# A change to a kernel

A Trainium2 kernel in Tile for eight cores. Each change is traced through the code before it is run; then its result is given, and at the end why.

## The inputs

From the reference program:

~~~python
D_MODEL = 1024
BATCH = 1
SEQ = 512
DEPTH = 1
CTX_LEN = 256
GRID_W = 64
CONV_W = 1024
CONV_K = 31
LRU_W = 1024
LRU_HEADS = 16
LRU_HD = LRU_W // LRU_HEADS
LRU_CONV_K = 4
LRU_PAD = ((LRU_CONV_K - 1) // 2, LRU_CONV_K // 2)
LRU_C = 8.0
FFN_W = 2560
FFN_K = 3
N_MOD = 6
EPS = 1e-6
IN_W = 2 * CONV_W + 2 * LRU_W + 2 * D_MODEL
SPLIT_IN = (2 * CONV_W, 2 * CONV_W + LRU_W, 2 * CONV_W + 2 * LRU_W)
kernel_name = 'hybrid_conformer_rglru_prefix_dit'
_drawn_inputs = setup_float32
def setup_float32(seed: int = 0) -> dict:
    key = jax.random.key(0)
    ks = jax.random.split(key, 32)
    def nrm(k, shape, scale):
        return jax.random.normal(k, shape, jnp.float32) * scale
    def gain(k, shape):
        return 1.0 + 0.05 * jax.random.normal(k, shape, jnp.float32)
    u = jax.random.uniform(ks[21], (DEPTH, 2, LRU_W), jnp.float32, minval=0.9, maxval=0.999)
    a = u ** (1.0 / LRU_C)
    lam = jnp.log(a) - jnp.log1p(-a)
    return {
        'x': nrm(ks[0], (BATCH, SEQ, D_MODEL), 1.0),
        'c': nrm(ks[1], (BATCH, D_MODEL), 1.0),
        'ctx': nrm(ks[2], (BATCH, CTX_LEN, D_MODEL), 1.0),
        'c_ctx': nrm(ks[3], (D_MODEL,), 1.0),
        'w_ada': nrm(ks[4], (DEPTH, D_MODEL, N_MOD * D_MODEL), 0.5 * D_MODEL ** -0.5),
        'b_ada': nrm(ks[5], (DEPTH, N_MOD * D_MODEL), 0.02),
        'g_pre_mix': gain(ks[6], (DEPTH, D_MODEL)),
        'g_post_mix': gain(ks[7], (DEPTH, D_MODEL)),
        'g_pre_ffn': gain(ks[8], (DEPTH, D_MODEL)),
        'g_post_ffn': gain(ks[9], (DEPTH, D_MODEL)),
        'w_in': nrm(ks[10], (DEPTH, D_MODEL, IN_W), D_MODEL ** -0.5),
        'dw_conv': nrm(ks[11], (DEPTH, CONV_K, CONV_W), CONV_K ** -0.5),
        'ln_conv_g': gain(ks[12], (DEPTH, CONV_W)),
        'ln_conv_b': nrm(ks[13], (DEPTH, CONV_W), 0.02),
        'w_proj_conv': nrm(ks[14], (DEPTH, CONV_W, D_MODEL), CONV_W ** -0.5),
        'lru_conv_w': nrm(ks[15], (DEPTH, LRU_CONV_K, LRU_W), LRU_CONV_K ** -0.5),
        'lru_conv_b': nrm(ks[16], (DEPTH, LRU_W), 0.02),
        'w_rgate': nrm(ks[17], (DEPTH, 2, LRU_HEADS, LRU_HD, LRU_HD), LRU_HD ** -0.5),
        'b_rgate': nrm(ks[18], (DEPTH, 2, LRU_W), 0.02),
        'w_igate': nrm(ks[19], (DEPTH, 2, LRU_HEADS, LRU_HD, LRU_HD), LRU_HD ** -0.5),
        'b_igate': nrm(ks[20], (DEPTH, 2, LRU_W), 0.02),
        'lru_lambda': lam,
        'w_proj_lru': nrm(ks[22], (DEPTH, LRU_W, D_MODEL), LRU_W ** -0.5),
        'w_out': nrm(ks[23], (DEPTH, D_MODEL, D_MODEL), D_MODEL ** -0.5),
        'w_up': nrm(ks[24], (DEPTH, D_MODEL, 2 * FFN_W), D_MODEL ** -0.5),
        'dw_ffn': nrm(ks[25], (DEPTH, FFN_K, FFN_K, 2 * FFN_W), 1.0 / FFN_K),
        'w_down': nrm(ks[26], (DEPTH, FFN_W, D_MODEL), FFN_W ** -0.5),
    }
def setup_float32(seed=0):
    import zlib
    import numpy as np
    out = dict(_drawn_inputs(seed))
    spreads = {}
    factors = {'g_pre_mix': 3.248,
     'g_post_mix': 3.648,
     'g_pre_ffn': 2.975,
     'g_post_ffn': 3.782,
     'ln_conv_g': 24.687,
     'ln_conv_b': 59.267,
     'lru_conv_b': 2.753,
     'b_rgate': 26.615,
     'b_igate': 23.385}
    for name, (base, spread) in spreads.items():
        noise = np.random.default_rng([zlib.crc32(name.encode()), seed]).standard_normal(out[name].shape)
        drawn = base * np.exp(spread * noise) if base else spread * noise
        out[name] = __import__('jax').numpy.asarray(drawn.astype(out[name].dtype))
    for name, factor in factors.items():
        out[name] = (out[name] * factor).astype(out[name].dtype)
    return out
def setup_inputs():
    return {k: jnp.asarray(v).astype(jnp.bfloat16) for k, v in setup_float32(0).items()}
~~~

## The kernel

This version passes the check below.

~~~python
from concourse import mybir
import concourse.bass as bass
from concourse.libnrt import PhysicalAddress
from concourse.replica_groups import get_dma_mask_from_physical, logical_to_physical_core_id
BF = mybir.dt.bfloat16
F32 = mybir.dt.float32
A = mybir.AluOpType
F = mybir.ActivationFunctionType
EPS = 1e-6
CORES = ("core_a", "core_b", "hbm")
def input_shard_spec():
    return {
        "x": (None, CORES, None),
        "ctx": (None, CORES, None),
        "dw_conv": (None, None, CORES),
        "lru_conv_w": (None, None, CORES),
        "lru_conv_b": (None, CORES),
        "b_rgate": (None, None, CORES),
        "b_igate": (None, None, CORES),
        "lru_lambda": (None, None, CORES),
        "w_rgate": (None, None, CORES, None, None),
        "w_igate": (None, None, CORES, None, None),
    }
def kernel(tc, ins, outs):
    nc = tc.nc
    sp, act, dve, pool, pe = nc.sync, nc.scalar, nc.vector, nc.gpsimd, nc.tensor
    ins = {k: v[(slice(None),) * len(v.shape)] for k, v in ins.items()}
    pid = sp.partition_id()
    out = outs[0]
    w_in, w_ada, w_up, w_down = ins["w_in"][0], ins["w_ada"][0], ins["w_up"][0], ins["w_down"][0]
    def after(inst, first):
        tc.add_manual_dep(inst.ins, first.ins.name,
                          mybir.DependencyInfo(mybir.DependencyClass.Sync, mybir.DependencyReason.DATA),
                          reason="keep the DMA queues free for an exchange")
        return inst
    with tc.sbuf_pool(name="sb", bufs=1) as P, tc.sbuf_pool(name="ov", bufs=1) as OV, \
            tc.psum_pool(name="ps", bufs=2) as PS, tc.manual_schedule():
        def T(name, shape, dt=BF):
            return P.tile(shape, dt, name=name)
        def O(name, shape, off, dt=BF):
            return OV.tile(shape, dt, name=name, offset=off)
        def bank(name, dt=F32, tag="A", n=512):
            return PS.tile([128, n], dt, name=name, tag=tag, bufs={"A": 3, "B": 2, "S": 1}[tag])
        mods1 = T("mods1", [128, 8, 4], F32)
        mods2 = T("mods2", [128, 8, 4], F32)
        hfa = T("hfa", [128, 4, 8, 2, 96])
        hf = [hfa[:, i] for i in range(4)]
        uT = T("uT", [128, 8, 64])
        bT = T("bT", [128, 8, 64])
        mgT = T("mgT", [128, 8, 2, 64])
        h2f = [T(f"h2f{i}", [128, 8, 2, 64]) for i in range(4)]
        aT = [T("aT0", [128, 8, 64]), T("aT1", [128, 8, 64]), T("aT2", [64, 8, 64])]
        shared = [mods1, mods2, uT, bT, mgT, hfa] + h2f + aT
        wa1 = T("wa1", [128, 8, 256])
        wa2 = T("wa2", [128, 8, 512])
        wi = O("wi", [128, 4, 8, 128], 75264)
        wmg = O("wmg", [128, 8, 256], 83456)
        gw = T("gw", [128, 4, 128])
        wpl = O("wpl", [128, 8, 1024], 0)
        wpc = O("wpc", [128, 8, 1024], 16384)
        wo = O("wo", [128, 8, 1024], 32768)
        rowsc = T("rowsc", [16, 128])
        rowsa = T("rowsa", [56, 128])
        rowsb = T("rowsb", [24, 128])
        rows1 = T("rows1", [42, 128])
        rows3 = T("rows3", [9, 640])
        xo = T("xo", [96, 1024])
        ident = T("ident", [128, 128])
        identf = T("identf", [128, 128], F32)
        sel = T("sel", [128, 128], F32)
        onesm = T("onesm", [128, 128])
        one64 = T("one64", [128, 64])
        epst = T("epst", [128, 1], F32)
        dumm = T("dumm", [128, 1], F32)
        def kp(ap):
            return ap.rearrange("(k p) c -> p k c", p=128)
        act.dma_start(out=xo[0:64, :], in_=ins["x"][0])
        act.dma_start(out=xo[64:96, :], in_=ins["ctx"][0])
        sp.dma_start(out=rowsc[0:8, :], in_=ins["c"].rearrange("b (k p) -> (b k) p", p=128))
        sp.dma_start(out=wa1[:], in_=kp(w_ada[:, bass.ds(pid * 256, 256)]))
        def load_in(slot, col, k0=0, k1=8):
            return sp.dma_start(out=wi[:, slot, k0:k1], in_=kp(w_in[k0 * 128:k1 * 128, bass.ds(pid * 128 + col, 128)]))
        pool.memset(identf[:], 1.0)
        pool.affine_select(out=identf[:], in_=identf[:], compare_op=A.is_equal, fill=0.0, base=0,
                           pattern=[[-1, 128]], channel_multiplier=1)
        dve.memset(epst[:], EPS)
        act.activation(dumm[:], epst[:], F.Tanh)
        dve.tensor_copy(ident[:], identf[:])
        pool.dma_start(out=rowsc[8:16, :], in_=ins["c_ctx"].rearrange("(k p) -> k p", p=128))
        with tc.collective(replica_groups=[list(range(8))], shared_outs=[t[:] for t in shared], sems=20) as cc:
            def gather(i, dst, src, pat):
                cc.remote_dma_broadcast_einops(dst, src, remote_sem=cc.sems[i], repeat=pat)
                cc.wait_inc(cc.sems[i], 16, acquire=[dst])
            def alltoall(i, dst, src, pat):
                cc.remote_dma_broadcast_einops(dst, src, remote_sem=cc.sems[i], rearrange=pat)
                cc.wait_inc(cc.sems[i], 16, acquire=[dst])
            pool.dma_start(out=rowsa[0:8, :], in_=ins["g_pre_mix"].rearrange("b (k p) -> (b k) p", p=128))
            pool.dma_start(out=rowsa[8:56, :], in_=ins["b_ada"][0].rearrange("(k p) -> k p", p=128))
            pool.dma_start(out=rows1[31:35, :], in_=ins["lru_conv_w"][0])
            pool.dma_start(out=rows1[35:36, :], in_=ins["lru_conv_b"])
            pool.dma_start(out=rows1[36:38, :], in_=ins["b_rgate"][0])
            pool.dma_start(out=rows1[38:40, :], in_=ins["b_igate"][0])
            pool.dma_start(out=rows1[40:42, :], in_=ins["lru_lambda"][0])
            pool.dma_start(out=rows1[0:31, :], in_=ins["dw_conv"][0])
            sg = T("sg", [16, 128])
            srow = T("srow", [16, 128])
            sT = T("sT", [128, 16])
            act.activation(sg[:], rowsc[:], F.Tanh, scale=0.5)
            sr = dve.scalar_tensor_tensor(srow[:], sg[:], 1.0, rowsc[:], A.add, A.mult)
            after(load_in(0, 2048), sr)
            ssa = T("ssa", [96, 2], F32)
            rs = T("rs", [96, 1], F32)
            junk = T("junk", [96, 512])
            junkd = T("junkd", [96, 512])
            xn = T("xn", [96, 1024])
            dve.scalar_tensor_tensor(junk[:], xo[:, 0:512], 1.0, xo[:, 0:512], A.mult, A.mult,
                                     accum_out=ssa[:, 0:1])
            ps = bank("ps_s", BF, n=1024)
            pe.transpose(ps[:, 0:16], srow[:], ident[0:16, 0:16])
            dve.tensor_scalar(sT[:], ps[:, 0:16], 0.5, None, A.mult)
            sTv = sT[:].rearrange("p (v k) -> p v k", v=2)
            pr2 = T("pr2", [128, 56], F32)
            act.activation(dumm[:], epst[:], F.Sqrt)
            dve.scalar_tensor_tensor(junkd[:], xo[:, 512:1024], 1.0, xo[:, 512:1024], A.mult, A.mult,
                                     accum_out=ssa[:, 1:2])
            dve.tensor_tensor(rs[:], ssa[:, 0:1], ssa[:, 1:2], A.add)
            act.activation(rs[:], rs[:], F.Sqrt, bias=epst[0:96, :], scale=1.0 / 1024)
            dve.reciprocal(rs[:], rs[:])
            dve.tensor_scalar(xn[:], xo[:], rs[:], None, A.mult)
            m1s = T("m1s", [128, 4], F32)
            ps = bank("ps_m1")
            for t in range(2):
                for k in range(8):
                    pe.matmul(ps[:, 2 * t:2 * t + 2], wa1[:, k, t * 128:t * 128 + 128], sTv[:, :, k],
                              start=(k == 0), stop=(k == 7))
            m1l = act.copy(m1s[:], ps[:, 0:4])
            gather(0, mods1[:], m1s[:], "R p f -> S p R f")
            after(load_in(2, 1024), m1l)
            load_in(1, 0, 0, 4)
            ps = bank("ps_r2", BF, tag="S", n=1024)
            pe.transpose(ps[:, 0:56], rowsa[:], ident[0:56, 0:56])
            dve.tensor_copy(pr2[:], ps[:, 0:56])
            psx = [bank("ps_xl", BF, n=1024), bank("ps_xc", BF, n=1024)]
            for v, (a, n) in enumerate(((0, 64), (64, 32))):
                for k in range(8):
                    pe.transpose(psx[v][:, k * n:k * n + n], xn[a:a + n, k * 128:k * 128 + 128], ident[a:a + n, a:a + n])
            xoT = T("xoT", [128, 8, 64])
            pso = bank("ps_xo", BF, n=1024)
            for k in range(8):
                pe.transpose(pso[:, k * 64:k * 64 + 64], xo[0:64, k * 128:k * 128 + 128], ident[0:64, 0:64])
            def warm(n, tag="B"):
                ps = bank("ps_warm", tag=tag, n=1024 if tag == "B" else 512)
                for _ in range(n):
                    pe.matmul(ps[:, 0:512], ident[:], wa1[:, 0:2].rearrange("p k c -> p (k c)"), start=True, stop=True)
            warm(4)
            mv = mods1[:].rearrange("p r (t v) -> p (r t) v", v=2)
            shv = T("shv", [128, 8, 2], F32)
            gsc = T("gsc", [128, 8, 2], F32)
            def both(ap):
                return ap.unsqueeze(2).broadcast_to([128, 8, 2])
            dve.scalar_tensor_tensor(gsc[:], mv[:, 8:16], 1.0, both(pr2[:, 16:24]), A.add, A.add)
            dve.tensor_tensor(gsc[:], gsc[:], both(pr2[:, 0:8]), A.mult)
            dve.tensor_tensor(shv[:], mv[:, 0:8], both(pr2[:, 8:16]), A.add)
            hown = [T(f"hown{i}", [128, 2, 96]) for i in range(4)]
            for i in range(4):
                for k in (2 * i, 2 * i + 1):
                    act.activation(hown[i][:, k % 2, 64:96], psx[1][:, k * 32:k * 32 + 32], F.Identity,
                                   scale=gsc[:, k, 1:2], bias=shv[:, k, 1:2])
                    hl = dve.tensor_scalar(hown[i][:, k % 2, 0:64], psx[0][:, k * 64:k * 64 + 64],
                                           gsc[:, k, 0:1], shv[:, k, 0:1], A.mult, A.add)
                gather((1, 2, 16, 17)[i], hf[i].rearrange("p r k t -> p r (k t)"),
                       hown[i][:].rearrange("p k t -> p (k t)"), "R p f -> S p R f")
            dve.memset(gw[:], 0.0)
            lnr = T("lnr", [128, 1024])
            dve.memset(lnr[:], 0.0)
            pr1 = T("pr1", [128, 42], F32)
            ps = bank("ps_r1", BF, tag="S", n=1024)
            pe.transpose(ps[:, 0:42], rows1[:], ident[0:42, 0:42])
            dve.tensor_copy(pr1[:], ps[:, 0:42])
            hw = T("hw", [128, 31], F32)
            dve.tensor_scalar(hw[:], pr1[:, 0:31], 0.5, None, A.mult)
            dconv = T("dconv", [128, 29, 128])
            idb = ident[:].unsqueeze(1)
            for d0, d1, src in ((25, 29, pr1[:, 31:35]), (0, 25, hw[:, 6:31])):
                pool.tensor_tensor(dconv[:, d0:d1, :], idb.broadcast_to([128, d1 - d0, 128]),
                                   src.unsqueeze(2).broadcast_to([128, d1 - d0, 128]), A.mult)
            for h in range(2):
                dve.tensor_tensor(sel[:, h * 64:h * 64 + 64], identf[:, 0:64], identf[:, 64:128], A.add)
            dve.tensor_scalar(sel[:], sel[:], 1.0 / 1024, None, A.mult)
            dve.memset(onesm[:], 1.0 / 1024)
            dve.memset(one64[:], 1.0)
            mrow = T("mrow", [128, 64])
            dve.memset(mrow[:], 0.0)
            dve.memset(mrow[0:2, :], 0.5)
            xrl = T("xrl", [128, 515])
            xrc = T("xrc", [128, 259])
            vsp = T("vsp", [128, 542])
            for t, n in ((xrl, 512), (xrc, 256)):
                dve.memset(t[:, 0:1], 0.0)
                dve.memset(t[:, n + 1:n + 3], 0.0)
            dve.memset(vsp[:, 0:15], 0.0)
            dve.memset(vsp[:, 527:542], 0.0)
            for h in range(2):
                for g, nm in enumerate(("w_rgate", "w_igate")):
                    d = sp.dma_start(out=gw[h * 64:h * 64 + 64, 2 * g:2 * g + 2, h * 64:h * 64 + 64],
                                     in_=ins[nm][0, :, h].rearrange("d i j -> i d j"))
                    if h == g == 0:
                        after(d, hl)
            load_in(1, 0, 4, 8)
            load_in(3, 3072)
            sp.dma_start(out=lnr[0:1, :], in_=ins["ln_conv_g"])
            sp.dma_start(out=lnr[1:2, :], in_=ins["ln_conv_b"])
            for r0, nm in ((0, "g_pre_ffn"), (8, "g_post_mix"), (16, "g_post_ffn")):
                sp.dma_start(out=rowsb[r0:r0 + 8, :], in_=ins[nm].rearrange("b (k p) -> (b k) p", p=128))
            sp.dma_start(out=wmg[:], in_=kp(w_in[:, bass.ds(pid * 256 + 4096, 256)]))
            def load_sq(dst, name, k0, k1):
                return sp.dma_start(out=dst[:, k0:k1], in_=kp(ins[name][0, k0 * 128:k1 * 128]))
            for (a, b) in ((0, 4), (4, 8)):
                load_sq(wpl, "w_proj_lru", a, b)
            dwf = ins["dw_ffn"][0].rearrange("a b c -> (a b) c")
            sp.dma_start(out=rows3[:, 0:256], in_=dwf[:, bass.ds(pid * 320 + 64, 256)])
            sp.dma_start(out=rows3[:, 256:320], in_=dwf[:, bass.ds(pid * 320, 64)])
            sp.dma_start(out=rows3[:, 320:640], in_=dwf[:, bass.ds(pid * 320 + 2560, 320)])
            load_sq(wpc, "w_proj_conv", 0, 4)
            sp.dma_start(out=wa2[:], in_=kp(w_ada[:, bass.ds(pid * 512 + 2048, 512)]))
            warm(4)
            dve.tensor_copy(xoT[:].rearrange("p k t -> p (k t)"), pso[:, 0:512])
            sp8 = T("sp8", [128, 2], F32)
            p4 = T("p4", [128, 2], F32)
            n4 = T("n4", [128, 2], F32)
            hb = T("hb", [128, 4], F32)
            act.activation(sp8[:], pr1[:, 40:42], F.Softplus, scale=-1.0)
            dve.tensor_scalar(p4[:], sp8[:], 4.0, None, A.mult)
            dve.tensor_scalar(n4[:], sp8[:], -4.0, None, A.mult)
            dve.tensor_scalar(hb[:], pr1[:, 36:40], 0.5, None, A.mult)
            act.activation(dumm[:], epst[:], F.Exp)
            def hlat(k):
                return hf[k // 2][:, :, k % 2, 0:64]
            def proj(ps_ap, w_of_k, rhs_of_k):
                for k in range(8):
                    pe.matmul(ps_ap, w_of_k(k), rhs_of_k(k), start=(k == 0), stop=(k == 7))
            xf = T("xf", [128, 1024])
            sgg = T("sgg", [128, 512])
            def hctx(k):
                return hf[k // 2][:, :, k % 2, 64:96]
            psr, psg, psv = bank("ps_xrl"), bank("ps_g"), bank("ps_v")
            psrc = bank("ps_xrc", tag="B", n=1024)
            def part(ps_ap, slot, rhs, i):
                for k in (2 * i, 2 * i + 1):
                    pe.matmul(ps_ap, wi[:, slot, k, :], rhs(k), start=(k == 0), stop=(k == 7))
            for i in range(4):
                part(psrc[:, 0:256], 0, hctx, i)
                part(psr[:], 0, hlat, i)
                if i < 3:
                    part(psg[:], 2, hlat, i)
            xcf = T("xcf", [128, 256], F32)
            act.copy(xrc[:, 1:257], psrc[:, 0:256])
            act.copy(xrl[:, 1:513], psr[:])
            act.activation(xcf[:], psrc[:, 0:256], F.Identity, scale=pr1[:, 32:33], bias=pr1[:, 35:36])
            part(psg[:], 2, hlat, 3)
            for j, o in ((0, (xcf[:],)), (2, (xcf[:],)), (3, (xf[:, 0:256], xf[:, 768:1024]))):
                for d in o:
                    dve.scalar_tensor_tensor(d, xrc[:, j:j + 256], pr1[:, 31 + j:32 + j], xcf[:], A.mult, A.add)
            ps = bank("ps_cl", tag="B", n=1024)
            for j in range(4):
                pe.matmul(ps[:, 0:512], dconv[:, 25 + j, :], xrl[:, j:j + 512], start=(j == 0), stop=(j == 3))
            act.activation(xf[:, 256:768], ps[:, 0:512], F.Identity, bias=pr1[:, 35:36])
            act.activation(sgg[:], psg[:], F.Tanh, scale=0.5)
            rr = [O(f"rr{d}", [128, 768], 49152 + d * 3072, F32) for d in range(2)]
            aa = [O(f"aa{d}", [128, 768], 55296 + d * 3072, F32) for d in range(2)]
            th = [O(f"th{d}", [128, 768], 61440 + d * 1536) for d in range(2)]
            e2 = [T(f"e2{d}", [128, 768], BF) for d in range(2)]
            ww = [O(f"ww{d}", [128, 768], 64512 + d * 1536) for d in range(2)]
            ii = [O(f"ii{d}", [128, 768], 67584 + d * 1536) for d in range(2)]
            hh = [O(f"hh{d}", [128, 768], 70656 + d * 1536) for d in range(2)]
            def gate(d, g, dst):
                pg = bank(f"ps_g{d}{g}", tag="B", n=1024)
                w = gw[:, 2 * g + d, :]
                if d == 0:
                    pe.matmul(pg[:, 512:1024], w, xf[:, 256:768], start=True, stop=True)
                    pe.matmul(pg[:, 256:512], w, xf[:, 0:256], start=True, stop=True)
                    src = pg[:, 256:1024]
                else:
                    pe.matmul(pg[:, 0:512], w, xf[:, 256:768], start=True, stop=True)
                    pe.matmul(pg[:, 512:768], w, xf[:, 768:1024], start=True, stop=True)
                    src = pg[:, 0:768]
                act.activation(dst[:], src, F.Tanh, scale=0.5, bias=hb[:, 2 * g + d:2 * g + d + 1])
            proj(psv[:], lambda k: wi[:, 1, k, :], hlat)
            dve.scalar_tensor_tensor(vsp[:, 15:527], sgg[:], 1.0, psv[:], A.add, A.mult)
            xv = [xf[:, 0:768], xf[:, 256:1024]]
            us = T("us", [128, 512])
            psc = bank("ps_conv")
            cpart = T("cpart", [128, 512], F32)
            def dtaps(a, b):
                for j in range(a, b):
                    if j == 0:
                        dve.tensor_scalar(cpart[:], vsp[:, 0:512], hw[:, 0:1], None, A.mult)
                    else:
                        dve.scalar_tensor_tensor(cpart[:], vsp[:, j:j + 512], hw[:, j:j + 1], cpart[:], A.mult, A.add)
            dtaps(0, 2)
            def taps(a, b):
                for j in range(a, b):
                    pe.matmul(psc[:], dconv[:, j - 6, :], vsp[:, j:j + 512], start=(j == 6), stop=(j == 30))
            for d in range(2):
                gate(d, 0, rr[d])
                if d == 0:
                    gate(d, 1, ii[d])
                    taps(6, 10)
                else:
                    taps(10, 13)
                    gate(d, 1, ii[d])
                    taps(13, 22)
                    pr3 = T("pr3", [128, 24], F32)
                    ps3 = bank("ps_r3", BF, tag="S", n=1024)
                    pe.transpose(ps3[:, 0:24], rowsb[:], ident[0:24, 0:24])
                    gb5 = T("gb5", [128, 8], F32)
                    ps5 = bank("ps_g5")
                    for k in range(8):
                        pe.matmul(ps5[:, k:k + 1], lnr[:, k * 128:k * 128 + 128], ident[:, 0:1], start=True, stop=True)
                    taps(22, 31)
                act.activation(aa[d][:], rr[d][:], F.Exp, scale=n4[:, d:d + 1], bias=n4[:, d:d + 1])
                pool.tensor_tensor(e2[d][:], aa[d][:], aa[d][:], A.mult)
                act.activation(th[d][:], rr[d][:], F.Tanh, scale=p4[:, d:d + 1], bias=p4[:, d:d + 1])
                dve.scalar_tensor_tensor(ii[d][:], ii[d][:], 1.0, xv[d], A.add, A.mult)
                dtaps(2 + 2 * d, 4 + 2 * d)
                dve.scalar_tensor_tensor(ww[d][:], e2[d][:], 1.0, th[d][:], A.add, A.mult)
                if d == 1:
                    dve.tensor_copy(pr3[:], ps3[:, 0:24])
                    dve.tensor_scalar(gb5[:], ps5[:, 0:8], 0.5, None, A.mult)
                    ucp = dve.tensor_tensor(us[:], cpart[:], psc[:], A.add)
                    alltoall(3, uT[:], us[:].rearrange("p (s t) -> p s t", s=8), "R p S t -> S p R t")
            dg5 = O("dg5", [128, 8, 128], 87552)
            pool.tensor_tensor(dg5[:], idb.broadcast_to([128, 8, 128]),
                               gb5[:].unsqueeze(2).broadcast_to([128, 8, 128]), A.mult)
            act.activation(dumm[:], epst[:], F.Sqrt)
            for d in range(2):
                act.activation(ww[d][:], ww[d][:], F.Sqrt, scale=0.25)
            after(load_sq(wpc, "w_proj_conv", 4, 8), ucp)
            def load_wo(a, b):
                return sp.dma_start(out=wo[:, :, a:b], in_=kp(ins["w_out"][0][:, a:b]))
            load_wo(0, 512)
            load_wo(512, 768)
            psgt = bank("ps_gt")
            proj(psgt[:], lambda k: wi[:, 3, k, :], hlat)
            gl = T("gl", [128, 512])
            sq = T("sq", [128, 512])
            act.activation(sq[:], uT[:].rearrange("p k t -> p (k t)"), F.Square)
            act.activation(gl[:], psgt[:], F.Gelu_apprx_tanh)
            act.activation(dumm[:], epst[:], F.Sqrt)
            def scan(d, first):
                if first:
                    dve.tensor_tensor(ii[d][:], ii[d][:], ww[d][:], A.mult)
                elif d == 0:
                    dve.tensor_tensor_scan(hh[d][:], aa[d][:], ii[d][:], 0.0, A.mult, A.add)
                else:
                    dve.tensor_tensor_scan(hh[d][:, ::-1], aa[d][:, ::-1], ii[d][:, ::-1], 0.0, A.mult, A.add)
            scan(0, True)
            scan(0, False)
            scan(1, True)
            def bc_t(ap):
                return ap.unsqueeze(2).broadcast_to([128, ap.shape[1], 64])
            def bc_k(ap, n=8):
                return ap.unsqueeze(1).broadcast_to([128, n, 64])
            mgs = T("mgs", [128, 8, 2, 64])
            psm = [bank(f"ps_mg{t}") for t in range(2)]
            def mgate(t, a, b):
                for k in range(a, b):
                    pe.matmul(psm[t][:], wmg[:, k, t * 128:t * 128 + 128], hlat(k), start=(k == 0), stop=(k == 7))
            mgate(0, 0, 3)
            psl = bank("ps_ln", tag="S")
            for k in range(8):
                pe.matmul(psl[:, 0:64], onesm[:], uT[:, k, :], start=(k == 0), stop=(k == 7))
            for k in range(8):
                pe.matmul(psl[:, 64:128], onesm[:], sq[:, k * 64:k * 64 + 64], start=(k == 0), stop=(k == 7))
            mgate(0, 3, 8)
            mgate(1, 0, 2)
            mu = T("mu", [128, 64], F32)
            var = T("var", [128, 64], F32)
            std = T("std", [128, 64], F32)
            rstd = T("rstd", [128, 64])
            dve.tensor_copy(mu[:], psl[:, 0:64])
            dve.tensor_tensor(var[:], mu[:], mu[:], A.mult)
            dve.tensor_tensor(var[:], psl[:, 64:128], var[:], A.subtract)
            dve.tensor_scalar(var[:], var[:], 0.0, None, A.max)
            act.activation(std[:], var[:], F.Sqrt, bias=epst[:])
            act.activation(dumm[:], epst[:], F.Tanh)
            ug = T("ug", [128, 8, 64])
            lth = T("lth", [128, 8, 64])
            ca = T("ca", [128, 8, 64])
            with nc.allow_low_precision(reason="a normaliser rounded once"):
                dve.reciprocal(rstd[:], std[:])
            dve.tensor_tensor(ug[:], uT[:], bc_k(rstd[:]), A.mult)
            mrl = dve.scalar_tensor_tensor(mrow[0:1, :], mu[0:1, :], -0.5, rstd[0:1, :], A.mult, A.mult)
            scan(1, False)
            psw = [bank(f"ps_w{i}", tag="B", n=1024) for i in range(2)]
            for k in range(8):
                o = psw[k // 4][:, k % 4 * 64:k % 4 * 64 + 64]
                pe.matmul(o, dg5[:, k, :], ug[:, k, :], start=True, stop=False)
                pe.matmul(o, lnr[:, k * 128:k * 128 + 128], mrow[:], start=False, stop=True)
            mgate(1, 2, 8)
            m2s = T("m2s", [128, 4], F32)
            ps = bank("ps_m2", tag="S")
            for t in range(4):
                for k in range(8):
                    pe.matmul(ps[:, t:t + 1], wa2[:, k, t * 128:t * 128 + 128], sTv[:, 0:1, k],
                              start=(k == 0), stop=(k == 7))
            for i in range(2):
                s, w = slice(4 * i, 4 * i + 4), psw[i][:, 0:256].rearrange("p (k t) -> p k t", k=4)
                act.activation(lth[:, s], w, F.Tanh)
                dve.scalar_tensor_tensor(ca[:, s], lth[:, s], 1.0, w, A.add, A.mult)
            bs = T("bs", [128, 512])
            dve.tensor_tensor(bs[:], hh[0][:, 256:768], hh[1][:, 0:512], A.add)
            bm = dve.tensor_tensor(bs[:], bs[:], gl[:], A.mult)
            alltoall(4, bT[:], bs[:].rearrange("p (s t) -> p s t", s=8), "R p S t -> S p R t")
            for t in range(2):
                mgl = act.activation(mgs[:, :, t, :], psm[t][:].rearrange("p (s t) -> p s t", s=8), F.Tanh, scale=0.5)
            act.copy(m2s[:], ps[:, 0:4])
            gather(6, mods2[:], m2s[:], "R p f -> S p R f")
            alltoall(5, mgT[:].rearrange("p r a t -> p r (a t)"), mgs[:].rearrange("p s a t -> p s (a t)"), "R p S t -> S p R t")
            act.activation(dumm[:], epst[:], F.Sqrt)
            after(load_wo(768, 1024), bm)
            tga = mgT[:, 0:4].rearrange("p r a t -> p (r a) t")
            tgb = mgT[:, 4:8].rearrange("p r a t -> p (r a) t")
            def square(ps_ap, w, src, js=range(8), ks=range(8)):
                for k in ks:
                    for n, j in enumerate(js):
                        pe.matmul(ps_ap[:, n * 64:n * 64 + 64], w[:, k, j * 128:j * 128 + 128], src[:, k, :],
                                  start=(k == 0 and n == 0), stop=(k == 7 and n == len(js) - 1))
            m2v = mods2[:].rearrange("p r t -> p (r t)")
            gg1 = T("gg1", [128, 8], F32)
            gsc2 = T("gsc2", [128, 8], F32)
            sh2 = T("sh2", [128, 8])
            gg2 = T("gg2", [128, 8])
            dve.tensor_tensor(gg1[:], m2v[:, 0:8], pr2[:, 24:32], A.add)
            dve.scalar_tensor_tensor(gg1[:], gg1[:], 0.5, pr3[:, 8:16], A.mult, A.mult)
            dve.scalar_tensor_tensor(gsc2[:], m2v[:, 16:24], 1.0, pr2[:, 40:48], A.add, A.add)
            dve.tensor_tensor(gsc2[:], gsc2[:], pr3[:, 0:8], A.mult)
            dve.tensor_tensor(sh2[:], m2v[:, 8:16], pr2[:, 32:40], A.add)
            dve.tensor_tensor(gg2[:], m2v[:, 24:32], pr2[:, 48:56], A.add)
            dve.tensor_tensor(gg2[:], gg2[:], pr3[:, 16:24], A.mult)
            def di(t):
                return {4: 0, 0: 9, 1: 18}[t]
            prf = T("prf", [128, 5, 9], F32)
            ps = bank("ps_rf", BF, tag="S", n=1024)
            for t in range(5):
                pe.transpose(ps[:, t * 16:t * 16 + 9], rows3[:, t * 128:t * 128 + 128], ident[0:9, 0:9])
            dve.tensor_copy(prf[:], ps[:, 0:80].rearrange("p (t j) -> p t j", t=5)[:, :, 0:9])
            dff = O("dff", [128, 27, 128], 75264)
            zp = [O(f"zp{t}", [128, 10, 66], 59392 + t * 1344) for t in range(4)] + [T("zp4", [128, 10, 66])]
            for t in (2, 3, 4, 0, 1):
                pool.memset(zp[t][:], 0.0)
            for t in (4, 0, 1):
                pool.tensor_tensor(dff[:, di(t):di(t) + 9, :], idb.broadcast_to([128, 9, 128]),
                                   prf[:, t].unsqueeze(2).broadcast_to([128, 9, 128]), A.mult)
            dg = O("dg", [128, 8, 128], 87552)
            pool.tensor_tensor(dg[:], idb.broadcast_to([128, 8, 128]), gg2[:].unsqueeze(2).broadcast_to([128, 8, 128]), A.mult)
            psa = bank("ps_ya")
            square(psa, wpc, ca)
            ma = T("ma", [128, 8, 64])
            dve.scalar_tensor_tensor(ma[:], tga, 1.0, psa[:].rearrange("p (k t) -> p k t", k=8), A.add, A.mult)
            mm = T("mm", [128, 8, 64])
            for i, (a, b) in enumerate(((0, 4), (4, 8))):
                s = slice(a, b)
                psb = bank(f"ps_yb{i}")
                square(psb, wpl, bT, range(a, b))
                dve.scalar_tensor_tensor(mm[:, s], tgb[:, s], 1.0,
                                         psb[:, 0:(b - a) * 64].rearrange("p (k t) -> p k t", k=b - a), A.add, A.mult)
                dve.tensor_tensor(mm[:, s], mm[:, s], ma[:, s], A.add)
            psy = [bank("ps_y0"), bank("ps_y1")]
            for i in range(2):
                for q in range(2):
                    square(psy[q], wo, mm, range(4 * q, 4 * q + 4), range(4 * i, 4 * i + 4))
            onepart = [slice(0, 4), slice(4, 8)]
            def rstd_of(name, sqt, scale):
                p = bank(name + "_p", tag="S")
                for k in range(8):
                    pe.matmul(p[:, 0:64], onesm[:], sqt[:, k, :], start=(k == 0), stop=(k == 7))
                s = T(name + "_s", [128, 64], F32)
                r = T(name + "_r", [128, 64])
                act.activation(s[:], p[:, 0:64], F.Sqrt, bias=epst[:], scale=scale)
                with nc.allow_low_precision(reason="a normaliser rounded once"):
                    dve.reciprocal(r[:], s[:])
                return r
            warm(2)
            sqy = T("sqy", [128, 8, 64])
            yg = T("yg", [128, 8, 64])
            for i, s in enumerate(onepart):
                w = psy[i][:, 0:256].rearrange("p (k t) -> p k t", k=4)
                act.activation(sqy[:, s], w, F.Square)
                dve.tensor_tensor(yg[:, s], w, bc_t(gg1[:, s]), A.mult)
            r1 = rstd_of("ry", sqy, 0.25)
            warm(8)
            x1 = T("x1", [128, 8, 64])
            sqx = T("sqx", [128, 8, 64])
            for s in onepart:
                dve.tensor_tensor(yg[:, s], yg[:, s], bc_k(r1[:], 4), A.mult)
            for s in onepart:
                dve.tensor_tensor(x1[:, s], yg[:, s], xoT[:, s], A.add)
            act.activation(sqx[:, 0:4], x1[:, 0:4], F.Square)
            dve.tensor_tensor(sqx[:, 4:8], x1[:, 4:8], x1[:, 4:8], A.mult)
            x1g = T("x1g", [128, 8, 64])
            dve.tensor_tensor(x1g[:], x1[:], bc_t(gsc2[:]), A.mult)
            r2 = rstd_of("rx", sqx, 1.0)
            h2 = [T(f"h2{i}", [128, 2, 64]) for i in range(4)]
            for i in range(4):
                s = slice(2 * i, 2 * i + 2)
                dve.tensor_tensor(h2[i][:], x1g[:, s], bc_k(r2[:], 2), A.mult)
                h2l = dve.tensor_tensor(h2[i][:], h2[i][:], bc_t(sh2[:, s]), A.add)
                gather((7, 8, 18, 19)[i], h2f[i][:].rearrange("p r k t -> p r (k t)"), h2[i][:].rearrange("p k t -> p (k t)"), "R p f -> S p R f")
            wu = O("wu", [128, 8, 640], 49152)
            after(sp.dma_start(out=wu[:, :, 256:320], in_=kp(w_up[:, bass.ds(pid * 320, 64)])), mgl)
            sp.dma_start(out=wu[:, :, 320:640], in_=kp(w_up[:, bass.ds(pid * 320 + 2560, 320)]))
            sp.dma_start(out=wu[:, :, 0:256], in_=kp(w_up[:, bass.ds(pid * 320 + 64, 256)]))
            wd = [O("wd0", [128, 8, 1024], 32768), O("wd1", [128, 8, 1024], 16384), O("wd2", [128, 4, 1024], 0)]
            wdv = w_down.rearrange("(r c) d -> c r d", c=320)
            wd2v = w_down.rearrange("(r p c) d -> p c r d", p=2, c=320)
            for p in range(2):
                sp.dma_start(out=wd[2][p * 64:p * 64 + 64], in_=wd2v[p, 0:64])
            def load_wd(t, r):
                c = 64 + 128 * t
                return sp.dma_start(out=wd[t][:, r:r + 4], in_=wdv[c:c + 128, r:r + 4])
            after(load_wd(1, 0), h2l)
            load_wd(1, 4)
            load_wd(0, 0)
            load_wd(0, 4)
            act.activation(dumm[:], epst[:], F.Silu)
            x1t = O("x1t", [128, 512], 83456, F32)
            gt2 = O("gt2", [128, 512], 85504)
            pg = bank("ps_gt2", tag="B", n=1024)
            for k in range(8):
                h, j = k // 4, k % 4
                pe.matmul(pg[h * 64:h * 64 + 64, j * 128:j * 128 + 128], one64[:], dg[:, k, :], start=True, stop=True)
            px = bank("ps_x1t", BF, tag="B", n=2048)
            for k in range(8):
                h, j = k // 4, k % 4
                pe.transpose(px[h * 64:h * 64 + 64, j * 128:j * 128 + 128], x1[:, k, :], ident[:])
            act.copy(gt2[:], pg[:, 0:512])
            dve.tensor_copy(x1t[:], px[:, 0:512])
            warm(6, "A")
            def up_part(t, p, i):
                for k in (2 * i, 2 * i + 1):
                    pe.matmul(p[:], wu[:, k, t * 128:t * 128 + 128], h2f[i][:, :, k % 2, :], start=(k == 0), stop=(k == 7))
            def up_copy(t, p):
                act.copy(zp[t][:, 1:9, 1:65], p[:].rearrange("p (r c) -> p r c", r=8))
            def up(t):
                p = bank(f"ps_z{t}")
                for i in range(4):
                    up_part(t, p, i)
                up_copy(t, p)
            def tap(t, j):
                return zp[t][:, j // 3:j // 3 + 8, j % 3:j % 3 + 64]
            def conv(t):
                p = bank(f"ps_c{t}")
                a = 3 if t == 1 else 0
                for j in range(a, 9):
                    pe.matmul(p[:], dff[:, di(t) + j, :], tap(t, j), start=(j == a), stop=(j == 8))
                return p
            def grid(ap):
                return ap.rearrange("p (r c) -> p r c", r=8)
            pr9 = O("pr9", [128, 9, 512], 66048)
            cg = T("cg", [128, 1024])
            def products(js):
                for j in js:
                    act.activation(grid(pr9[:, j, :]), tap(3, j), F.Copy, scale=prf[:, 3, j:j + 1])
            q9 = pr9[:].rearrange("p j n -> p (j n)")
            part1 = T("part1", [128, 512], F32)
            sm1 = T("sm1", [128, 512])
            def tapped(dst, t, j):
                if j == 0:
                    dve.tensor_scalar(grid(dst[:]), tap(t, j), prf[:, t, j:j + 1], None, A.mult)
                else:
                    dve.scalar_tensor_tensor(grid(dst[:]), tap(t, j), prf[:, t, j:j + 1], grid(dst[:]), A.mult, A.add)
            sl = [T("sl0", [128, 512]), T("sl1", [128, 512]), T("sl2", [64, 512])]
            at = [T("at0", [128, 512]), T("at1", [128, 512]), T("at2", [64, 512])]
            def send(t):
                alltoall(9 + t, aT[t][:], at[t][:].rearrange("p (s t) -> p s t", s=8), "R p S t -> S p R t")
            a2 = T("a2", [128, 512], F32)
            pz = [bank("ps_z2"), bank("ps_z3")]
            for t, i in ((2, 0), (3, 0), (2, 1), (3, 1), (2, 2), (2, 3), (3, 2), (3, 3)):
                up_part(t, pz[t - 2], i)
                if i == 3:
                    up_copy(t, pz[t - 2])
            for j in range(7):
                tapped(a2, 2, j)
            products(range(0, 4))
            pool.tensor_tensor(cg[:], q9[:, 0:1024], q9[:, 1024:2048], A.add)
            up(4)
            products(range(4, 5))
            up(1)
            products(range(5, 8))
            pool.tensor_tensor(q9[:, 0:1024], q9[:, 2048:3072], q9[:, 3072:4096], A.add)
            pc4 = conv(4)
            act.activation(sl[1][:], pc4[:], F.Silu)
            products(range(8, 9))
            for d, t, j in ((part1, 1, 0), (a2, 2, 7), (part1, 1, 1), (a2, 2, 8), (part1, 1, 2)):
                tapped(d, t, j)
            act.activation(sl[2][:], a2[64:128, :], F.Silu)
            a2l = dve.tensor_tensor(at[2][:], a2[0:64, :], sl[2][:], A.mult)
            send(2)
            up(0)
            pc1 = conv(1)
            dve.tensor_tensor(sm1[:], part1[:], pc1[:], A.add)
            dve.tensor_tensor(at[1][:], sm1[:], sl[1][:], A.mult)
            send(1)
            dve.tensor_tensor(cg[:], cg[:], q9[:, 0:1024], A.add)
            dve.tensor_tensor(cg[:, 0:512], cg[:, 0:512], cg[:, 512:1024], A.add)
            dve.tensor_tensor(cg[:, 0:512], cg[:, 0:512], q9[:, 4096:4608], A.add)
            act.activation(sl[0][:], cg[:, 0:512], F.Silu)
            aP2 = T("aP2", [128, 4, 64])
            pairs = aT[2][:].rearrange("c (r p) t -> c p r t", p=2)
            pool.tensor_copy(aP2[0:64], pairs[:, 0])
            sp.dma_start(out=aP2[64:128], in_=pairs[:, 1])
            pc = conv(0)
            dve.tensor_tensor(at[0][:], pc[:], sl[0][:], A.mult)
            send(0)
            act.activation(dumm[:], epst[:], F.Sqrt)
            psf = [bank(f"ps_f{q}") for q in range(2)]
            def down(q, n, t):
                lhs = aP2 if t == 2 else aT[t]
                m = lhs.shape[1]
                for r in range(m):
                    for h in range(2):
                        c = h * 512 + q * 256
                        pe.matmul(psf[q][h * 64:h * 64 + 64, 0:256], lhs[:, r, :], wd[t][:, r, c:c + 256],
                                  start=(n == 0 and r == 0), stop=(n == 2 and r == m - 1))
            for q in range(2):
                down(q, 0, 2)
            for q in range(2):
                down(q, 1, 1)
            jf = T("jf", [128, 256])
            s = [T(f"rf_s{q}", [128, 1], F32) for q in range(2)]
            r3 = T("rf_r", [128, 1], F32)
            fg = [T(f"fg{q}", [128, 256], F32) for q in range(2)]
            ob = [T(f"ob{q}", [128, 256]) for q in range(2)]
            p = bank("rf_p", tag="S")
            for q in range(2):
                c = slice(q * 256, q * 256 + 256)
                down(q, 2, 0)
                act.activation(jf[:], psf[q][:, 0:256], F.Square, accum_out=s[q][:])
                dve.tensor_tensor(fg[q][:], psf[q][:, 0:256], gt2[:, c], A.mult)
            for q in range(2):
                pe.matmul(p[:, 0:1], sel[:], s[q][:], start=(q == 0), stop=(q == 1))
            act.activation(r3[:], p[:, 0:1], F.Sqrt, bias=epst[:])
            dve.reciprocal(r3[:], r3[:])
            for q in range(2):
                c = slice(q * 256, q * 256 + 256)
                dve.scalar_tensor_tensor(ob[q][:], fg[q][:], r3[:], x1t[:, c], A.mult, A.add)
            fin = hfa[:].rearrange("p i r k t -> p (i r k t)")[:, 0:4096].rearrange("p (q r c) -> p q r c", q=2, r=8)
            for arm in tc.SwitchCoreId([mybir.EngineType.Pool]):
                me = arm.logical % 8
                root = PhysicalAddress.from_phys(logical_to_physical_core_id(arm.logical - me, arm.node_id_4),
                                                 node_id=arm.node_id_4)
                for q, h in ((0, 0), (0, 1), (1, 0), (1, 1)):
                    p = slice(h * 64, h * 64 + 64)
                    cc.remote_dma(fin[p, q, me], ob[q][p], remote_sem=cc.sems[12 + 2 * q + h], pid=root.pnc, routing_id=root.rid,
                                  dma_engine_mask=get_dma_mask_from_physical(arm.pa.phys, root.phys))
                if me == 0:
                    masks = [get_dma_mask_from_physical(logical_to_physical_core_id(c, arm.node_id_4), root.phys)
                             for c in range(arm.logical, arm.logical + 8)]
                    for q, h in ((0, 0), (0, 1), (1, 0), (1, 1)):
                        cc.wait_inc(cc.sems[12 + 2 * q + h], sum(bin(m).count("1") for m in masks),
                                    acquire=[fin[h * 64:h * 64 + 64, q]])
            ov = out[0].rearrange("(r t) c -> t r c", t=64)
            for q in range(2):
                for h, e in ((0, sp), (1, act)):
                    c = h * 512 + q * 256
                    e.dma_start(out=ov[:, :, c:c + 256], in_=fin[h * 64:h * 64 + 64, q])
~~~

## The check

Each version is built for the chip and then run in the instruction-level simulator with its race detector on. The run must end, and the outputs must be finite and agree with the reference within bounds. A version can fail by a data race, a semaphore race, a deadlock, NaN or inf, wrong values, a read of memory that it has not written, or a refusal by the build. The simulator fills memory that was never written with NaN and refuses most reads of bytes that still belong to an earlier tile. Tile gives a tile its slot at its first write; tiles of one tag take their slots in the order in which the code first writes them, while other ready work may be reordered; a deadlock over slots is found when the kernel is built. The race detector takes semaphore waits and drains, with what follows from them, as order. Queue order serves between TensorE's matmuls and transposes, except in the row-tile case below; on another engine it does not order a compute instruction's write after an earlier compute instruction's read, whatever the distance. It also counts as data races, when nothing orders them, two engines on one PSUM bank and 32-partition quadrant, reads included; two matmuls from different row tiles of one tiling mode into one bank and quadrant; and two Pool instructions in which different Q7 cores both read or both write the same 16 partitions, the cores being counted from each operand's start partition. A wait on an engine's compute instruction covers its earlier compute instructions. Most reads of SBUF or PSUM bytes last written under another tensor's name are refused, padding included.

## Change 1, to the kernel above

~~~diff
--- before.py
+++ after.py
@@ -136,7 +136,6 @@
             m1l = act.copy(m1s[:], ps[:, 0:4])
             gather(0, mods1[:], m1s[:], "R p f -> S p R f")
             after(load_in(2, 1024), m1l)
-            load_in(1, 0, 0, 4)
             ps = bank("ps_r2", BF, tag="S", n=1024)
             pe.transpose(ps[:, 0:56], rowsa[:], ident[0:56, 0:56])
             dve.tensor_copy(pr2[:], ps[:, 0:56])
@@ -206,7 +205,7 @@
                                      in_=ins[nm][0, :, h].rearrange("d i j -> i d j"))
                     if h == g == 0:
                         after(d, hl)
-            load_in(1, 0, 4, 8)
+            load_in(1, 0)
             load_in(3, 3072)
             sp.dma_start(out=lnr[0:1, :], in_=ins["ln_conv_g"])
             sp.dma_start(out=lnr[1:2, :], in_=ins["ln_conv_b"])
@@ -222,8 +221,8 @@
             sp.dma_start(out=rows3[:, 256:320], in_=dwf[:, bass.ds(pid * 320, 64)])
             sp.dma_start(out=rows3[:, 320:640], in_=dwf[:, bass.ds(pid * 320 + 2560, 320)])
             load_sq(wpc, "w_proj_conv", 0, 4)
-            sp.dma_start(out=wa2[:], in_=kp(w_ada[:, bass.ds(pid * 512 + 2048, 512)]))
-            warm(4)
+            sp.dma_start(out=wa2[:, 0:6], in_=kp(w_ada[0:768, bass.ds(pid * 512 + 2048, 512)]))
+            warm(3)
             dve.tensor_copy(xoT[:].rearrange("p k t -> p (k t)"), pso[:, 0:512])
             sp8 = T("sp8", [128, 2], F32)
             p4 = T("p4", [128, 2], F32)
@@ -323,30 +322,35 @@
                 act.activation(th[d][:], rr[d][:], F.Tanh, scale=p4[:, d:d + 1], bias=p4[:, d:d + 1])
                 dve.scalar_tensor_tensor(ii[d][:], ii[d][:], 1.0, xv[d], A.add, A.mult)
                 dtaps(2 + 2 * d, 4 + 2 * d)
-                dve.scalar_tensor_tensor(ww[d][:], e2[d][:], 1.0, th[d][:], A.add, A.mult)
-                if d == 1:
+                if d == 0:
+                    dve.scalar_tensor_tensor(ww[d][:], e2[d][:], 1.0, th[d][:], A.add, A.mult)
+                else:
                     dve.tensor_copy(pr3[:], ps3[:, 0:24])
                     dve.tensor_scalar(gb5[:], ps5[:, 0:8], 0.5, None, A.mult)
                     ucp = dve.tensor_tensor(us[:], cpart[:], psc[:], A.add)
                     alltoall(3, uT[:], us[:].rearrange("p (s t) -> p s t", s=8), "R p S t -> S p R t")
+                    dve.scalar_tensor_tensor(ww[d][:], e2[d][:], 1.0, th[d][:], A.add, A.mult)
             dg5 = O("dg5", [128, 8, 128], 87552)
             pool.tensor_tensor(dg5[:], idb.broadcast_to([128, 8, 128]),
                                gb5[:].unsqueeze(2).broadcast_to([128, 8, 128]), A.mult)
             act.activation(dumm[:], epst[:], F.Sqrt)
             for d in range(2):
                 act.activation(ww[d][:], ww[d][:], F.Sqrt, scale=0.25)
-            after(load_sq(wpc, "w_proj_conv", 4, 8), ucp)
+            after(sp.dma_start(out=wa2[:, 6:8], in_=kp(w_ada[768:1024, bass.ds(pid * 512 + 2048, 512)])), ucp)
+            load_sq(wpc, "w_proj_conv", 4, 8)
             def load_wo(a, b):
                 return sp.dma_start(out=wo[:, :, a:b], in_=kp(ins["w_out"][0][:, a:b]))
             load_wo(0, 512)
             load_wo(512, 768)
+            prf = T("prf", [128, 5, 9], F32)
+            psrf = bank("ps_rf", BF, tag="S", n=1024)
+            for t in range(5):
+                pe.transpose(psrf[:, t * 16:t * 16 + 9], rows3[:, t * 128:t * 128 + 128], ident[0:9, 0:9])
             psgt = bank("ps_gt")
             proj(psgt[:], lambda k: wi[:, 3, k, :], hlat)
             gl = T("gl", [128, 512])
             sq = T("sq", [128, 512])
             act.activation(sq[:], uT[:].rearrange("p k t -> p (k t)"), F.Square)
-            act.activation(gl[:], psgt[:], F.Gelu_apprx_tanh)
-            act.activation(dumm[:], epst[:], F.Sqrt)
             def scan(d, first):
                 if first:
                     dve.tensor_tensor(ii[d][:], ii[d][:], ww[d][:], A.mult)
@@ -356,7 +360,6 @@
                     dve.tensor_tensor_scan(hh[d][:, ::-1], aa[d][:, ::-1], ii[d][:, ::-1], 0.0, A.mult, A.add)
             scan(0, True)
             scan(0, False)
-            scan(1, True)
             def bc_t(ap):
                 return ap.unsqueeze(2).broadcast_to([128, ap.shape[1], 64])
             def bc_k(ap, n=8):
@@ -373,6 +376,12 @@
             for k in range(8):
                 pe.matmul(psl[:, 64:128], onesm[:], sq[:, k * 64:k * 64 + 64], start=(k == 0), stop=(k == 7))
             mgate(0, 3, 8)
+            m2s = T("m2s", [128, 4], F32)
+            psm2 = bank("ps_m2", tag="B", n=1024)
+            for t in range(4):
+                for k in range(8):
+                    pe.matmul(psm2[:, t:t + 1], wa2[:, k, t * 128:t * 128 + 128], sTv[:, 0:1, k],
+                              start=(k == 0), stop=(k == 7))
             mgate(1, 0, 2)
             mu = T("mu", [128, 64], F32)
             var = T("var", [128, 64], F32)
@@ -382,8 +391,11 @@
             dve.tensor_tensor(var[:], mu[:], mu[:], A.mult)
             dve.tensor_tensor(var[:], psl[:, 64:128], var[:], A.subtract)
             dve.tensor_scalar(var[:], var[:], 0.0, None, A.max)
+            scan(1, True)
             act.activation(std[:], var[:], F.Sqrt, bias=epst[:])
-            act.activation(dumm[:], epst[:], F.Tanh)
+            act.activation(gl[:], psgt[:], F.Gelu_apprx_tanh)
+            act.copy(m2s[:], psm2[:, 0:4])
+            gather(6, mods2[:], m2s[:], "R p f -> S p R f")
             ug = T("ug", [128, 8, 64])
             lth = T("lth", [128, 8, 64])
             ca = T("ca", [128, 8, 64])
@@ -398,24 +410,17 @@
                 pe.matmul(o, dg5[:, k, :], ug[:, k, :], start=True, stop=False)
                 pe.matmul(o, lnr[:, k * 128:k * 128 + 128], mrow[:], start=False, stop=True)
             mgate(1, 2, 8)
-            m2s = T("m2s", [128, 4], F32)
-            ps = bank("ps_m2", tag="S")
-            for t in range(4):
-                for k in range(8):
-                    pe.matmul(ps[:, t:t + 1], wa2[:, k, t * 128:t * 128 + 128], sTv[:, 0:1, k],
-                              start=(k == 0), stop=(k == 7))
             for i in range(2):
                 s, w = slice(4 * i, 4 * i + 4), psw[i][:, 0:256].rearrange("p (k t) -> p k t", k=4)
                 act.activation(lth[:, s], w, F.Tanh)
                 dve.scalar_tensor_tensor(ca[:, s], lth[:, s], 1.0, w, A.add, A.mult)
+            dve.tensor_copy(prf[:], psrf[:, 0:80].rearrange("p (t j) -> p t j", t=5)[:, :, 0:9])
             bs = T("bs", [128, 512])
             dve.tensor_tensor(bs[:], hh[0][:, 256:768], hh[1][:, 0:512], A.add)
             bm = dve.tensor_tensor(bs[:], bs[:], gl[:], A.mult)
             alltoall(4, bT[:], bs[:].rearrange("p (s t) -> p s t", s=8), "R p S t -> S p R t")
             for t in range(2):
                 mgl = act.activation(mgs[:, :, t, :], psm[t][:].rearrange("p (s t) -> p s t", s=8), F.Tanh, scale=0.5)
-            act.copy(m2s[:], ps[:, 0:4])
-            gather(6, mods2[:], m2s[:], "R p f -> S p R f")
             alltoall(5, mgT[:].rearrange("p r a t -> p r (a t)"), mgs[:].rearrange("p s a t -> p s (a t)"), "R p S t -> S p R t")
             act.activation(dumm[:], epst[:], F.Sqrt)
             after(load_wo(768, 1024), bm)
@@ -440,11 +445,6 @@
             dve.tensor_tensor(gg2[:], gg2[:], pr3[:, 16:24], A.mult)
             def di(t):
                 return {4: 0, 0: 9, 1: 18}[t]
-            prf = T("prf", [128, 5, 9], F32)
-            ps = bank("ps_rf", BF, tag="S", n=1024)
-            for t in range(5):
-                pe.transpose(ps[:, t * 16:t * 16 + 9], rows3[:, t * 128:t * 128 + 128], ident[0:9, 0:9])
-            dve.tensor_copy(prf[:], ps[:, 0:80].rearrange("p (t j) -> p t j", t=5)[:, :, 0:9])
             dff = O("dff", [128, 27, 128], 75264)
             zp = [O(f"zp{t}", [128, 10, 66], 59392 + t * 1344) for t in range(4)] + [T("zp4", [128, 10, 66])]
             for t in (2, 3, 4, 0, 1):
@@ -598,14 +598,14 @@
             a2l = dve.tensor_tensor(at[2][:], a2[0:64, :], sl[2][:], A.mult)
             send(2)
             up(0)
+            dve.tensor_tensor(cg[:], cg[:], q9[:, 0:1024], A.add)
+            dve.tensor_tensor(cg[:, 0:512], cg[:, 0:512], cg[:, 512:1024], A.add)
+            dve.tensor_tensor(cg[:, 0:512], cg[:, 0:512], q9[:, 4096:4608], A.add)
+            act.activation(sl[0][:], cg[:, 0:512], F.Silu)
             pc1 = conv(1)
             dve.tensor_tensor(sm1[:], part1[:], pc1[:], A.add)
             dve.tensor_tensor(at[1][:], sm1[:], sl[1][:], A.mult)
             send(1)
-            dve.tensor_tensor(cg[:], cg[:], q9[:, 0:1024], A.add)
-            dve.tensor_tensor(cg[:, 0:512], cg[:, 0:512], cg[:, 512:1024], A.add)
-            dve.tensor_tensor(cg[:, 0:512], cg[:, 0:512], q9[:, 4096:4608], A.add)
-            act.activation(sl[0][:], cg[:, 0:512], F.Silu)
             aP2 = T("aP2", [128, 4, 64])
             pairs = aT[2][:].rearrange("c (r p) t -> c p r t", p=2)
             pool.tensor_copy(aP2[0:64], pairs[:, 0])
~~~

### Trace

1. The hunks in order.
 - `load_in(1, 0, 0, 4)` goes; `load_in(1, 0, 4, 8)` becomes `load_in(1, 0)`: `wi` slot 1, one DMA on SP.
 - `wa2` is loaded in two pieces, k 0..5 early and k 6..7 after `ucp`; `warm(4)` becomes `warm(3)` (tag B).
 - For d = 1, the `ww[1]` product moves behind `us` and `alltoall(3, ...)`.
 - The five `rows3` transposes move up before `psgt`, into `psrf`, tag S; `prf` is declared there.
 - The Gelu of `psgt` (tag A) moves behind `std`; two dummy activations go.
 - `scan(1, True)` moves behind the clamp of `var`.
 - The `m2s` matmuls move up, from tag S to `psm2`, tag B; their copy and `gather(6, ...)` (semaphore 6) move up.
 - `dve.tensor_copy(prf[:], psrf...)` is placed behind the `ca` loop; the old block goes.
 - The three `cg` adds and the Silu to `sl[0]` move before `conv(1)`.

2. `load_in(1, 0)`: k0=0, k1=8, so `wi[:, 1, 0:8]` receives rows 0..1023 of `w_in`. Its first reader is `proj(psv[:], lambda k: wi[:, 1, k, :], hlat)`, later in the code. All eight k are written under the name `wi` and Tile makes the readers wait. Closed by that line.

3. `wa2`: the first DMA covers `wa2[:, 0:6]` from rows 0..767, six blocks of 128. The second covers `wa2[:, 6:8]` from rows 768..1023, two blocks. Both use 512 columns from `pid * 512 + 2048`. Together they are the eight blocks that the loop `for k in range(8)` reads. The second is issued after `ucp`, which depends on `psc` and `cpart` and on nothing from `wa2`, so that wait has no cycle. `warm(3)` writes and drops a PSUM tile as before, and uses `wa1`, loaded at the start.

4. `ww[1]`: its operands `e2[1]` and `th[1]` are written before in the code and have no later writer before the Sqrt. The reader `act.activation(ww[d][:], ww[d][:], F.Sqrt, scale=0.25)` stays behind it. `alltoall(3)` reads only `us`. Nothing changes in value.

5. Tag S has one slot: `{"A": 3, "B": 2, "S": 1}[tag]`. Its tiles, in the order of first writes around the change, are `ps_r3`, `ps_rf`, `ps_ln`, and much later `ry_p`.
 - `ps_r3`: written by a transpose in the d = 1 loop, last read by `dve.tensor_copy(pr3[:], ps3[:, 0:24])`. That copy stands before the `psrf` transposes and needs only `ps3`, so `ps_rf` gets the slot.
 - `ps_rf`: written by five transposes, t=0 into columns 0..8, t=2 into 32..40, t=4 into 64..72. `rows3` was fully loaded by three SP DMAs covering columns 0..255, 256..319 and 320..639. The last read is `dve.tensor_copy(prf[:], psrf[:, 0:80]...)`.
 - `ps_ln`: first written by `pe.matmul(psl[:, 0:64], onesm[:], uT[:, k, :], ...)`, which needs the slot of `ps_rf`, hence the `prf` copy.
 Question: can the `prf` copy run before `psl` has been written?

6. VectorE work in the code's order after `psrf`: `scan(0, True)`, `scan(0, False)`, `dve.tensor_copy(mu[:], psl[:, 0:64])`, the `var` chain, `scan(1, True)`, the reciprocal to `rstd`, `ug`, `mrl`, `scan(1, False)`, two `ca` operations, then the `prf` copy. The third of these reads `psl`. The kernel is inside `tc.manual_schedule()`, so the printed order is taken as each engine's order.
 - VectorE stands at `mu`, waiting for the `psl` matmuls.
 - TensorE stands at the first `psl` matmul, waiting for the slot that `ps_rf` holds.
 - `ps_rf` is released only by the `prf` copy, ten or so instructions behind `mu` on VectorE.
 The `ca` operations tighten the knot: they read `psw`, produced from `ug`, which needs `rstd`, `std`, `var` and so `psl`. The Trainium skill's PSUM page describes eight banks per partition; here tag A takes three, tag B two tiles of two banks, tag S one, which makes 8, so no spare bank can serve `psl`.

7. Does anything break the cycle? `psrf` and `psl` are different tiles of one tag, and first writes of one tag keep the code's order, so `psl` cannot precede `psrf`. A move of the `prf` copy ahead of `mu` would be needed. It has no data dependence on `mu`, so a scheduler free to pick any ready VectorE work could do it; under `tc.manual_schedule()` no such move is expected. In the earlier code the transposes sat after `psl` and the old `ps_m2` had been consumed, and the copy followed the transposes at once, so the cycle is new. This is followed to a failure: a slot cycle, found at the build.

8. Remaining: tag B. After the four gate tiles come `psm2`, `psw[0]`, `psw[1]`, with two slots. `psw[1]` needs the release of `psm2` through `act.copy(m2s[:], psm2[:, 0:4])`. On ScalarE that copy follows `std` and Gelu, which need `var` and `psgt`; neither needs `psw[1]`. The copy's source is written before `psw` on TensorE. This chain closes by itself once `psl` exists.

9. Tag A: `psgt` is now held until the later Gelu. `ps_mg0` and `ps_mg1` take the other two slots, freed by `us` and `gb5`. The next A tile is `ps_ya`, after the Gelu in the code. `bm` reads `gl` behind its Gelu write. No cycle.

10. `gather(6)` now precedes exchange 4 on every core alike and uses semaphore 6 alone. Its `m2s` is written by the copy just above. Its first consumers, `gg1` and the rest, come later. It waits only for peers' `m2s`, none of which needs exchange 4 or 5.

11. The `cg` adds: `q9[:, 0:1024]` is written by the Pool sum and `q9[:, 4096:4608]` by `products(range(8, 9))`, both earlier in the code. `cg[:]` comes from the first Pool add. `sl[0]` is read only after `conv(0)`. On VectorE the adds now stand before `sm1`, which needs `pc1`; `conv(1)` does not need `cg`. Legal in order.

12. `scan(1, True)` reads `ii[1]` and `ww[1]` after its Sqrt, and `scan(1, False)` still follows it. Closed.

13. Weighing: exchanges, loads and reordered arithmetic close. The single S slot is held by `psrf` while its only reader stands behind a reader of `psl`, which needs that same slot. In printed order this occurs on every run and does not depend on timing. The residual doubt is a builder that would hoist the `prf` copy despite the manual schedule. The forecast is a deadlock over the PSUM slot, reported by the build.

Verdict before the run: it deadlocks (chance of passing: 6 in 100).

### Result

The version deadlocked.

~~~text
concourse.bass_interp.DeadlockException: Deadlock detected!
Tile ps_ln_519 (needed by I-520, InstMatmult from kernel.py::375) is waiting for a slot of tag 'S' of pool 'ps' (bufs=1); all of that tag's slots are held by ps_rf_493.
If the tiles on a line above must be live at the same time, raise bufs= for their tag or give some of them another tag.
Core 0, ins I-521, InstMatmult from kernel.py::375 deadlocked waiting for instruction I-520, InstMatmult from kernel.py::375 to start in instruction I-521
Core 0, ins I-522, InstMatmult from kernel.py::375 deadlocked waiting for instruction I-521, InstMatmult from kernel.py::375 to start in instruction I-522
Core 0, ins I-528, InstMatmult from kernel.py::377 deadlocked waiting for instruction I-527, InstMatmult from kernel.py::375 to start in instruction I-528
Core 0, ins I-529, InstMatmult from kernel.py::377 deadlocked waiting for instruction I-527, InstMatmult from kernel.py::375 to start in instruction I-529
Core 0, ins I-529, InstMatmult from kernel.py::377 deadlocked waiting for instruction I-528, InstMatmult from kernels/tile_own_7
~~~

## Trying a fix

Steps 5 to 7 found this fault: `ps_ln_519`, wanted by I-520, lacks the one S slot, held by `ps_rf_493`; the message is cut. The repair must put the `prf` copy ahead of `mu` on VectorE; behind `scan(0, False)` it keeps the early transposes.

~~~diff
--- before.py
+++ after.py
@@ -361,4 +361,5 @@
             scan(0, True)
             scan(0, False)
+            dve.tensor_copy(prf[:], psrf[:, 0:80].rearrange("p (t j) -> p t j", t=5)[:, :, 0:9])
             def bc_t(ap):
                 return ap.unsqueeze(2).broadcast_to([128, ap.shape[1], 64])
@@ -415,5 +416,4 @@
                 act.activation(lth[:, s], w, F.Tanh)
                 dve.scalar_tensor_tensor(ca[:, s], lth[:, s], 1.0, w, A.add, A.mult)
-            dve.tensor_copy(prf[:], psrf[:, 0:80].rearrange("p (t j) -> p t j", t=5)[:, :, 0:9])
             bs = T("bs", [128, 512])
             dve.tensor_tensor(bs[:], hh[0][:, 256:768], hh[1][:, 0:512], A.add)
~~~

The copy needs only the five transposes, which wait for `rows3` and the earlier `pr3` copy. It then frees the S slot before VectorE reaches `mu`. No tile or byte is added. The remaining risk is a fault that the build deadlock hid: tag B with `psm2` between the gate tiles and `psw`, the later Gelu on tag A, or the moved `gather(6, ...)`. Each chain closes in the printed order, so a pass is likely. Chance of passing: 89 in 100.

The patched version passed the check.

The run confirms that the build now orders the S tag and that the whole check passes; the patched version was not run on a chip. The patch cures the slot cycle, keeps the early transposes and the rest of the change, and adds no wait beyond the copy's own. "The repair must put the `prf` copy ahead of `mu`" is too strong: by the code, moving the `psrf` transposes behind the `psl` matmuls would also do, but would take back part of the change.

## Why change 1 failed

The deciding rule: a tag has `bufs` slots, its tiles are first written in the code's order, and when all the slots are held, a later tile waits until an earlier one's writes and reads are done. Under `tc.manual_schedule()` the `prf` copy did not move ahead.

Before the change, `ps_rf` was written after `ps_ln` and `ps_m2`, and its copy stood directly behind its transposes, so no reader of another S tile came between.

On a chip. The build stops while the instructions are being ordered, so no program exists and nothing reaches a chip.

The trace in hindsight. Steps 5 to 7 decided it, and they hold. The recount agrees: A three banks, B two tiles of two, S one, which makes 8; and "ten or so" is 11. Step 7 rested partly on a guess, that under `tc.manual_schedule()` the ready copy would not be hoisted; the message settles that it was not. The trace named no second fault, and none showed. Its closings for tags A and B, exchange 6, the split `wa2` load and the moved `cg` adds concern lines that stand unchanged in the patched version, which passed.

To carry over. When the writes or the readers of a tile in a one-slot tag are moved under a manual schedule, check that each of its readers stands ahead of every instruction on that reader's engine that needs the next tile of the tag, directly or through another engine.
